# A change to a kernel

A Trainium2 kernel in raw Bass. Each change is traced through the code before it is run; then its result is given, and at the end why.

## The inputs

From the reference program:

~~~python
D_MODEL = 1024
BATCH = 1
SEQ = 4096
DEPTH = 1
D_MIX = D_MODEL
POOL_WIDTH = D_MIX // 2
RWKV_WIDTH = D_MIX - POOL_WIDTH
POOL_WINDOWS = (2, 4, 8, 16)
POOL_GROUPS = len(POOL_WINDOWS)
POOL_GROUP_DIM = POOL_WIDTH // POOL_GROUPS
RWKV_HEAD_DIM = 64
RWKV_HEADS = RWKV_WIDTH // RWKV_HEAD_DIM
DECAY_LORA = 64
ICLR_LORA = 64
GN_EPS = 64e-5
NORM_EPS = 1e-6
OFF_POOL_V = 0
OFF_POOL_G = OFF_POOL_V + POOL_WIDTH
OFF_R = OFF_POOL_G + POOL_WIDTH
OFF_K = OFF_R + RWKV_WIDTH
OFF_V = OFF_K + RWKV_WIDTH
OFF_WD = OFF_V + RWKV_WIDTH
OFF_AD = OFF_WD + DECAY_LORA
OFF_RG = OFF_AD + ICLR_LORA
D_IN_PROJ = OFF_RG + RWKV_WIDTH
SHIFT_COLS = OFF_RG - OFF_R
kernel_name = "hymba_pool_rwkv7_hybrid"
_drawn_inputs = setup_inputs
def setup_inputs(seed: int = 0) -> dict:
    key = jax.random.key(seed)
    ks = jax.random.split(key, 24)
    f = jnp.float32
    L = DEPTH
    nrm = lambda k, shp, sc: jax.random.normal(k, shp, f) * sc
    return {
        "x": jax.random.normal(ks[0], (BATCH, SEQ, D_MODEL), f),
        "c": jax.random.normal(ks[1], (BATCH, D_MODEL), f),
        "w_ada": nrm(ks[2], (L, D_MODEL, 3 * D_MODEL), D_MODEL ** -0.5),
        "b_ada": nrm(ks[3], (L, 3 * D_MODEL), 0.01),
        "norm_gain": 1.0 + nrm(ks[4], (L, D_MODEL), 0.05),
        "w_in": nrm(ks[5], (L, D_MODEL, D_IN_PROJ), D_MODEL ** -0.5),
        "pool_w": nrm(ks[6], (L, POOL_GROUPS, POOL_GROUP_DIM, POOL_GROUP_DIM), POOL_GROUP_DIM ** -0.5),
        "pool_scale": 1.0 + nrm(ks[7], (L, POOL_WIDTH), 0.1),
        "mu": jax.random.uniform(ks[8], (L, SHIFT_COLS), f),
        "w0": jax.random.uniform(ks[9], (L, RWKV_WIDTH), f, minval=-6.0, maxval=1.0),
        "w_lora_up": nrm(ks[10], (L, DECAY_LORA, RWKV_WIDTH), 0.1 * DECAY_LORA ** -0.5),
        "a0": nrm(ks[11], (L, RWKV_WIDTH), 0.1),
        "a_lora_up": nrm(ks[12], (L, ICLR_LORA, RWKV_WIDTH), 0.1 * ICLR_LORA ** -0.5),
        "k_k": 0.85 + nrm(ks[13], (L, RWKV_WIDTH), 0.05),
        "k_a": 1.0 + nrm(ks[14], (L, RWKV_WIDTH), 0.05),
        "r_k": nrm(ks[15], (L, RWKV_HEADS, RWKV_HEAD_DIM), 0.1),
        "lnx_w": 1.0 + nrm(ks[16], (L, RWKV_WIDTH), 0.05),
        "lnx_b": nrm(ks[17], (L, RWKV_WIDTH), 0.01),
        "w_out": nrm(ks[18], (L, D_MIX, D_MODEL), D_MIX ** -0.5),
        "final_gain": 1.0 + nrm(ks[19], (D_MODEL,), 0.05),
    }
def setup_inputs(seed=0):
    import zlib
    import numpy as np
    out = dict(_drawn_inputs(seed))
    spreads = {}
    factors = {'b_ada': 4.5, 'w_lora_up': 8.0, 'a0': 3.273, 'lnx_w': 3.616, 'lnx_b': 27.007}
    for name, (base, spread) in spreads.items():
        noise = np.random.default_rng([zlib.crc32(name.encode()), seed]).standard_normal(out[name].shape)
        drawn = base * np.exp(spread * noise) if base else spread * noise
        out[name] = __import__('jax').numpy.asarray(drawn.astype(out[name].dtype))
    for name, factor in factors.items():
        out[name] = (out[name] * factor).astype(out[name].dtype)
    return out
~~~

## The kernel

This version passes the check below. Parts that the changes do not touch are left out, as marked.

~~~python
from contextlib import ExitStack
import math
import concourse.bass as bass
from concourse import mybir
F32 = mybir.dt.float32
BF16 = mybir.dt.bfloat16
ALU = mybir.AluOpType
ACT = mybir.ActivationFunctionType
AX = mybir.AxisListType
P = 128
D = 1024
KT = D // P
SEQ = 4096
POOLW = 512
PT = POOLW // P
RW = 512
NP = RW // P
HD = 64
# ... lines 19 to 21 left out
EPS = 1e-6
GN_EPS = 64e-5
KK_EPS = 1e-12
# ... lines 25 to 29 left out
C = 64
NC = T2 // C
MIX = 13
POOL_COLS = 2 * POOLW
R_COLS = MIX * P + RW
# ... lines 35 to 41 left out
for _n, _k in (("b_ada", 24), ("norm_gain", 8), ("mu", 13), ("pool_scale", 4), ("w0", 4), ("a0", 4),
               ("k_k", 4), ("k_a", 4), ("r_k", 4), ("lnx_w", 4), ("lnx_b", 4), ("c", 8)):
# ... lines 44 to 46 left out
    def __init__(self, sem, per, start=0):
        self.sem, self.per, self.start = sem, per, start
# ... lines 49 to 53 left out
    def block(self, n):
        self.n, self.count = n, {}
# ... lines 56 to 61 left out
    def wait(self, signal, k, back=0):
        self.eng.wait_ge(signal.sem, signal.at(self.n, k - back * signal.per))
# ... lines 64 to 67 left out
def rows_of(view, n):
    if isinstance(n, int):
        return view[n]
    part = view[bass.ds(n, 1)]
    return part.rearrange("a p d -> (a p) d") if len(part.shape) == 3 else part.rearrange("a p j d -> (a p) j d")
def let_through(eng, gate):
    eng.sem_inc(gate, 1)
def wide(v):
    return v.unsqueeze(2).broadcast_to([P, NP, T2])
# ... lines 77 to 80 left out
def build(nc, A, out):
    h1 = nc.dram_tensor("h1_dram", (SEQ, D), F32, kind="Internal").ap()
    xt = nc.dram_tensor("xt_dram", (N2, P, KT, T2), F32, kind="Internal").ap()
    ctx = ExitStack()
    with ctx:
        def sb(name, shape, dt=F32, stack=ctx):
            return stack.enter_context(nc.sbuf_tensor(name, shape, dt))
        def sem(name, stack=ctx):
            return stack.enter_context(nc.semaphore(name))
        bank = [ctx.enter_context(nc.psum_tensor(f"bank{b}", [P, 512], F32)) for b in range(8)]
        w2 = sb("w2", [P, KT, R_COLS])
        wo2 = sb("wo2", [P, NP, D])
# ... lines 93 to 96 left out
        head_sum = sb("head_sum", [P, P])
        rk_sum = sb("rk_sum", [P, NP, P])
# ... lines 99 to 102 left out
        ones = sb("ones", [P, HD])
        restart = sb("restart", [P, NP * T2])
        fgain = sb("fgain", [P, D])
        gate_row = sb("gate_row", [P, D])
# ... lines 107 to 109 left out
        gsc = sb("gsc", [P, KT])
        sc = sb("sc", [P, 3, KT])
        omu = sb("omu", [P, MIX])
        negv = sb("negv", [P, 2, NP])
        oka = sb("oka", [P, NP])
        eps = sb("eps", [P, 3])
        def v(name, t=0, n=1):
            return vec[:, ROWS[name][0] + t:ROWS[name][0] + t + n]
        pass1 = ExitStack()
        w1 = sb("w1", [P, KT, POOL_COLS], stack=pass1)
        wo1 = sb("wo1", [P, PT, D], stack=pass1)
        poolw = sb("poolw", [P, PT, P], stack=pass1)
        w2_loaded = sem("w2_loaded")
        sp_gate = sem("sp_gate")
        pe_gate = sem("pe_gate")
# ... lines 125 to 137 stand in the diff
            x_in = sb("x_in", [P, 2, D], stack=st)
            xr = sb("xr", [P, 2, D], stack=st)
            junk = sb("junk", [P, D], BF16, stack=st)
            stat = sb("stat", [P, 3, 2], stack=st)
            xT = sb("xT", [P, KT, T1], stack=st)
            u = sb("u", [P, PT, HALO + T1], stack=st)
            gate = sb("gate", [P, PT, T1], stack=st)
            win_a = sb("win_a", [P, PT, HALO + T1], stack=st)
            win_b = sb("win_b", [P, PT, HALO + T1], stack=st)
            diff = sb("diff", [P, PT, T1], stack=st)
            yc = sb("yc", [P, PT, T1], stack=st)
# ... lines 149 to 163 left out
            xT_ready = Signal(sem("xT_ready", st), KT)
# ... lines 165 to 170 left out
            pool_ps = Signal(sem("pool_ps", st), 2)
            yc_ready = Signal(sem("yc_ready", st), 2)
            out_ps = Signal(sem("out_ps", st), 4)
            h_ready = Signal(sem("h_ready", st), 4)
            x_v = A["x"][0].rearrange("(n j p) d -> n p j d", p=P, j=2)
# ... lines 176 to 182 stand in the diff
                    def load_x(n):
                        let_through(sp, sp_gate)
                        sp.dma_start(x_in[:, :, :], rows_of(x_v, n)).then_inc(x_loaded, 16)
                    def load_residual(n):
                        let_through(sp, sp_gate)
                        for j in range(2):
                            sp.dma_start(xr[:, j], rows_of(x_t, 2 * n + j)).then_inc(xr_loaded[j], 16)
                    def store(n):
                        for j in range(2):
                            sp.wait_ge(h_ready.sem, h_ready.at(n, 2 * j + 2))
                            let_through(sp, sp_gate)
                            sp.dma_start(rows_of(h1_t, 2 * n + j), xr[:, j]).then_inc(h_stored[j], 16)
                    def store_xT(n):
                        sp.wait_ge(xT_ready.sem, xT_ready.at(n, KT))
                        let_through(sp, sp_gate)
                        for j in range(2):
                            sp.dma_start(rows_of(xt, 2 * n + j), xT[:, :, j * T2:(j + 1) * T2]).then_inc(xT_stored, 16)
                    def step(n, more):
                        if more:
                            sp.wait_ge(xT_ps.sem, xT_ps.at(n, 4))
# ... lines 203 to 205 left out
                        for j in range(2):
                            sp.wait_ge(h_stored[j], n * 16)
                        load_residual(n)
                    for name, (r0, k) in ROWS.items():
                        src = flat_in[name] if name in flat_in else A[name][0]
                        sp.dma_start(rows[r0:r0 + k, :], src.rearrange("(k p) -> k p", p=P)).then_inc(rows_in, 16)
# ... lines 212 to 220 stand in the diff
                    store_xT(0)
                    with sp.Fori(1, N1 - 1) as n:
                        step(n, True)
                    step(N1 - 1, False)
                    store(N1 - 1)
                    for j in range(2):
                        sp.wait_ge(h_stored[j], 16 * N1)
                    sp.wait_ge(xT_stored, 32 * N1)
                @block.tensor
                def _(pe):
                    s = Steps(pe, None)
                    def transposes(n, first=False):
                        s.block(n)
                        s.wait(xn_ready, 1)
                        if not first:
                            s.wait(gx_ready, PT, back=1)
                            s.wait(gate_ready, 2, back=1)
                        for b in range(4):
                            for q in range(4):
# ... lines 240 to 251 stand in the diff
                                last.then_inc(proj_ps.sem, 1)
                    def mix_groups(n, first=False):
                        s.block(n)
                        s.wait(diff_ready, PT)
                        if not first:
                            s.wait(yc_ready, 2, back=1)
                        for g in range(PT):
                            last = nc.tensor.matmul(bank[4 + g // 2][:, (g % 2) * T1:(g % 2 + 1) * T1], poolw[:, g, :],
                                                    diff[:, g, :], start=True, stop=True)
                            if g % 2:
                                last.then_inc(pool_ps.sem, 1)
                    def project_out(n, j, halves=(0, 1), first=False):
                        s.block(n)
                        s.wait(yc_ready, 2)
                        for h in halves:
# ... lines 267 to 269 left out
                                s.wait(h_ready, 3 + h, back=1)
                            for k in range(PT):
                                last = nc.tensor.matmul(bank[6 + h][:, :], yc[:, k, j * P:(j + 1) * P],
                                                        wo1[:, k, h * 512:(h + 1) * 512], start=(k == 0), stop=(k == PT - 1))
                            last.then_inc(out_ps.sem, 1)
# ... lines 275 to 280 stand in the diff
                        project_out(n - 1, 0, first=first)
                        project_out(n - 1, 1, halves=(0,))
                        if more:
                            transposes(n + 1)
                        project_out(n - 1, 1, halves=(1,))
# ... lines 286 to 313 stand in the diff
                    with pe.Fori(2, N1 - 1) as n:
                        run(n)
                    run(N1 - 1, more=False)
                    mix_groups(N1 - 1)
                    for j in range(2):
                        project_out(N1 - 1, j)
                @block.scalar
                def _(act):
                    s = Steps(act, norm_own)
                    nc.scalar.preload_act_table_set("natural_log_exp_and_others")
# ... lines 324 to 331 stand in the diff
                        act.dma_start(fgain[:, :], A["final_gain"].rearrange("(a n) -> a n", a=1).partition_broadcast(P)).then_inc(small_in, 16)
                        act.dma_start(poolw[:, :, :], A["pool_w"][0].rearrange("g i o -> i g o")).then_inc(small_in, 16)
                        act.dma_start(up[0:LORA, :], A["w_lora_up"][0]).then_inc(small_in, 16)
                        act.dma_start(up[LORA:P, :], A["a_lora_up"][0]).then_inc(small_in, 16)
                    def norm(n, first=False):
                        s.block(n)
                        act.wait_ge(x_loaded, n * 16 + 16)
                        for j in range(2):
                            s(nc.scalar.activation(junk[:, :], x_in[:, j, :], ACT.Square, accum_out=stat[:, 0, j:j + 1]))
                        s(nc.scalar.activation(stat[:, 1, :], stat[:, 0, :], ACT.Ln, scale=1.0 / D, bias=eps[:, 0:1]))
                        s(nc.scalar.activation(stat[:, 2, :], stat[:, 1, :], ACT.Exp, scale=-0.5))
# ... lines 343 to 352 stand in the diff
                        for b in range(4):
                            s.wait(xT_ps, b + 1)
                            for q in range(2):
# ... lines 356 to 361 stand in the diff
                            s(nc.scalar.activation(u[:, :, 0:HALO], ident[:, 0:PT * HALO].rearrange("p (g h) -> p g h", g=PT),
                                                   ACT.Copy, scale=0.0), halo_ready)
                        else:
                            s.wait(diff_ready, PT, back=1)
                            s(nc.scalar.activation(u[:, :, 0:HALO], u[:, :, T1:T1 + HALO], ACT.Copy), halo_ready)
                        for g in range(PT):
                            s.wait(proj_ps, g // 2 + 1)
                            s(nc.scalar.activation(u[:, g, HALO:], bank[g // 2][:, (g % 2) * T1:(g % 2 + 1) * T1], ACT.Copy), u_ready)
                        if not first:
                            s.wait(yc_ready, 2, back=1)
                        for g in range(PT):
                            s.wait(proj_ps, g // 2 + 3)
                            s(nc.scalar.activation(gate[:, g, :], bank[2 + g // 2][:, (g % 2) * T1:(g % 2 + 1) * T1], ACT.Exp,
                                                   scale=-1.0), gx_ready)
                    def sigmoid(n):
                        s.block(n)
                        s.wait(gclamp_ready, 1)
                        s(nc.scalar.activation(gate[:, :, :], gate[:, :, :], ACT.Ln, bias=1.0), gln_own)
                        s(nc.scalar.activation(gate[:, :, :], gate[:, :, :], ACT.Exp, scale=-1.0), gsig_ready)
# ... lines 381 to 391 left out
                def _(pool):
                    n = [0]
                    def link(ins):
                        n[0] += 1
                        ins.then_inc(pool_link, 1)
                        pool.wait_ge(pool_link, n[0])
                    def band(t, pattern, base, mult, op, fill):
                        link(nc.gpsimd.affine_select(out=t, in_=t, compare_op=op, fill=fill, base=base,
                                                     pattern=pattern, channel_multiplier=mult))
# ... lines 401 to 406 stand in the diff
                    link(nc.gpsimd.memset(head_sum[:, :], 0.0))
                    link(nc.gpsimd.memset(head_sum[0:HD, 0:HD], 1.0))
                    link(nc.gpsimd.memset(head_sum[HD:P, HD:P], 1.0))
                    link(nc.gpsimd.tensor_scalar(head_mean[:, :], head_sum[:, :], 1.0 / HD, None, ALU.mult))
                    link(nc.gpsimd.tensor_tensor(center[:, :], ident[:, :], head_mean[:, :], ALU.subtract))
                    link(nc.gpsimd.memset(gram_mask[:, :], 1.0))
# ... lines 413 to 416 left out
                    for w, m in ((1, pair_mask), *zip(LEVELS, level_mask)):
                        link(nc.gpsimd.memset(m[:, :], 1.0))
# ... lines 419 to 424 left out
                                band(g, [[-2 * w, HD // (2 * w)], [0, 2 * w]], -w, 1, ALU.is_ge, 0.0)
                                band(g, [[2 * w, HD // (2 * w)], [0, 2 * w]], 2 * w - 1, -1, ALU.is_ge, 0.0)
                        late = m[:, :].rearrange("p (b j) -> p b j", j=2 * w)
                        link(nc.gpsimd.memset(late[:, :, 0:1] if w == 1 else late[:, :, w:], 0.0))
# ... lines 429 to 437 stand in the diff
                            last = nc.gpsimd.memset(inv_cnt[:, g, t:t + 1], 1.0 / min(t + 1, w))
                    last.then_inc(cnt_ready, 1)
                    def windows(n, first=False):
                        s.block(n)
# ... lines 442 to 445 left out
                        for g in range(PT):
                            w = WIN[g]
                            s(nc.gpsimd.tensor_tensor(win[g][:, g:, w - 1:], src[:, g:, w - 1:], src[:, g:, w - 1 - w // 2:HALO + T1 - w // 2],
                                                      ALU.add), win_ready)
                            src = win[g]
                    windows(0, first=True)
                    for k in range(KT):
                        pool.wait_ge(gate_used, k + 1)
                        pool.dma_start(w2[:, k], w_in_v[:, k, POOL_COLS:]).then_inc(w2_loaded, 16)
# ... lines 455 to 458 left out
                def _(dve):
                    s = Steps(dve, None)
                    n_link = [0]
                    def link(ins):
                        n_link[0] += 1
                        ins.then_inc(dve_link, 1)
                        dve.wait_ge(dve_link, n_link[0])
                    dve.wait_ge(vec_ps, 1)
                    nc.vector.tensor_copy(vec[:, :], bank[5][:, 0:NROWS]).then_inc(vec_ok, 1)
                    dve.wait_ge(vec_ok, 1)
                    dve.wait_ge(consts, 1)
                    dve.wait_ge(sc_exp, 1)
# ... lines 471 to 493 stand in the diff
                                                         gate_row[:, h * 512:(h + 1) * 512], ALU.add))
                        dve.wait_ge(wo1_in, 16)
                        for k in range(PT):
                            ins = nc.vector.scalar_tensor_tensor(out=wo1[:, k, :], in0=wo1[:, k, :], scalar=v("pool_scale", k),
                                                                 in1=gate_row[:, :], op0=ALU.mult, op1=ALU.mult)
                            if k < PT - 1:
                                link(ins)
                        ins.then_inc(wo1_ok, 1)
                    def clamp(n):
                        s.block(n)
                        s.wait(gx_ready, PT)
                        s(nc.vector.tensor_scalar(gate[:, :, :], gate[:, :, :], LN_MAX, None, ALU.min), gclamp_ready)
                    def gates(n):
                        s.block(n)
                        s.wait(gsig_ready, 1)
                        for b in range(2):
                            g = gate[:, 2 * b:2 * b + 2, :].rearrange("p g t -> p (g t)")
                            s(nc.vector.tensor_tensor(g, bank[2 + b][:, :], g, ALU.mult), gate_ready)
                    def differences(n, first=False):
# ... lines 513 to 516 left out
                        for g in range(PT):
                            s.wait(win_ready, g + 1)
                            if first:
                                s(nc.vector.tensor_tensor(diff[:, g, 0:16], win[g][:, g, HALO:HALO + 16], inv_cnt[:, g, :], ALU.mult), diff_first)
                                s(nc.vector.tensor_tensor(diff[:, g, 0:16], diff[:, g, 0:16], u[:, g, HALO:HALO + 16], ALU.subtract), diff_first)
                            s(nc.vector.scalar_tensor_tensor(out=diff[:, g, lo:], in0=win[g][:, g, HALO + lo:], scalar=1.0 / WIN[g],
                                                             in1=u[:, g, HALO + lo:], op0=ALU.mult, op1=ALU.subtract), diff_ready)
                    def mixed(n):
                        s.block(n)
                        for b in range(2):
                            s.wait(pool_ps, b + 1)
                            s(nc.vector.tensor_tensor(yc[:, 2 * b:2 * b + 2, :].rearrange("p g t -> p (g t)"), bank[4 + b][:, :],
                                                      gate[:, 2 * b:2 * b + 2, :].rearrange("p g t -> p (g t)"), ALU.mult), yc_ready)
                    def residual(n, j):
# ... lines 531 to 533 left out
                        for h in range(2):
                            s.wait(out_ps, 2 * j + h + 1)
                            s(nc.vector.tensor_tensor(xr[:, j, h * 512:(h + 1) * 512], bank[6 + h][:, :],
                                                      xr[:, j, h * 512:(h + 1) * 512], ALU.add), h_ready)
# ... lines 538 to 551 left out
        with ExitStack() as st:
# ... lines 553 to 557 left out
            junk = new("junk2", [P, D], BF16)
            hstat = new("hstat", [P, 3])
            xT = [new(f"xT2{j}", [P, KT, T2]) for j in range(2)]
            mix = new("mix", [P, MIX, T2])
            prev = new("prev", [P, MIX, 1 + T2])
# ... lines 563 to 575 left out
            LA = [new(f"LA{e}", [P, NP, NC, 2, C]) for e in range(2)]
            BK = new("BK", [P, NP, NC, 2, C])
            SM = [[new(f"SM{j}{e}", [P, NP, 2, C]) for e in range(2)] for j in range(NC)]
            SV = [new(f"SV{e}", [P, NP, HD]) for e in range(2)]
            UV = [new(f"UV{e}", [P, NP, HD]) for e in range(2)]
            BT = [new(f"BT{e}", [P, NC, NP, HD]) for e in range(2)]
            AI = [new(f"AI{j}", [P, NP, HD]) for j in range(NC)]
            XX = [new(f"XX{j}", [P, 2, NP, HD]) for j in range(NC)]
            XV = [new(f"XV{j}", [P, NP, HD]) for j in range(NC)]
            R = new("R", [P, NP, HD])
            Vt = new("Vt", [P, NC, NP, HD])
            Y = new("Y", [P, NP, T2])
# ... lines 588 to 605 left out
            mix_in = signal("mix_in", MIX)
# ... lines 607 to 670 left out
            SLOTS = [(gr, q, k) for gr, (_, n, _) in enumerate(GROUPS) for q in range(n) for k in (0, KT // 2)]
# ... lines 672 to 682 left out
            with nc.Block() as block:
                @block.sync
                def _(sp):
                    def load_xT(n, par, first=False):
                        if not first:
                            sp.wait_ge(group_ps.sem, group_ps.at(n - 2, 5))
                            let_through(sp, sp_gate)
                        sp.dma_start(xT[par][:, :, :], rows_of(xt, n)).then_inc(xT_loaded[par], 16)
                    def store(n):
                        sp.wait_ge(out_ready.sem, out_ready.at(n, 1))
                        let_through(sp, sp_gate)
                        sp.dma_start(rows_of(out_t, n), hr[:, :]).then_inc(stored, 16)
                        sp.wait_ge(stored, n * 16 + 16)
                    def run(n, first, ahead, par):
                        if ahead == 2:
                            load_xT(n + 2, par)
                        if not first:
                            store(n - 1)
                            let_through(sp, sp_gate)
                        sp.dma_start(hr[:, :], rows_of(h1_t, n)).then_inc(h_loaded, 16)
                    load_xT(0, 0, True)
                    load_xT(1, 1, True)
                    sp.wait_ge(wo2_ready, 1)
                    each_block(sp, run)
                    store(N2 - 1)
                @block.tensor
                def _(pe):
# ... lines 710 to 712 left out
                    pe.wait_ge(w2_loaded, 16 * (KT + 1))
                    pe.wait_ge(zero_ready, 1)
                    def project(m, n, par, prologue=False):
                        gr, q, k0 = SLOTS[m]
                        t0, w, b = GROUPS[gr]
                        if q == 0 and k0 == 0:
                            if gr == 0:
                                pe.wait_ge(xT_loaded[par], (n - par) * 8 + 16)
                            elif gr > 1:
                                nx.wait(mix_ready, gr - 1)
                            elif not prologue:
                                s.wait(prep_ready, 1)
                        for k in range(k0, k0 + KT // 2):
                            last = nc.tensor.matmul(bank[b][:, q * P:(q + 1) * P], w2[:, k, (t0 + q) * P:(t0 + q + 1) * P], xT[par][:, k, :],
                                                    start=(k == 0), stop=(k == KT - 1))
                        if q == w - 1 and k0:
                            last.then_inc(group_ps.sem, 1)
                    def low_rank():
                        nx.wait(mix_ready, 1)
                        nx.wait(th_ready, 1)
                        for p in range(NP):
                            for i, (part, rhs) in enumerate(((slice(0, LORA), th[0:LORA, :]), (slice(LORA, P), mix[LORA:P, 12, :]))):
                                last = nc.tensor.matmul(bank[2 + i][:, p * P:(p + 1) * P], up[part, p * P:(p + 1) * P], rhs,
                                                        start=True, stop=True)
                                if p == NP - 1:
                                    last.then_inc(lora_ps.sem, 1)
                    def key_norm():
                        nx.wait(kk2_ready, 1)
                        nc.tensor.matmul(bank[4][:, :], head_sum[:, :], rn[:, :, :].rearrange(flat), start=True, stop=True)\
                            .then_inc(norm_ps.sem, 1)
                    def bonus_sum():
                        nx.wait(rk_ready, 1)
                        nx.wait(rg_ready, 1)
                        for p in range(NP):
                            last = nc.tensor.matmul(bank[1][:, p * P:(p + 1) * P], rk_sum[:, p], rk[:, p], start=True, stop=True)
                        last.then_inc(bonus_ps.sem, 1)
# ... lines 749 to 752 left out
                    def out_half(h):
                        pv.wait(y2_ready, 1)
                        for p in range(NP):
                            last = nc.tensor.matmul(bank[(4, 7)[h]][:, :], Y[:, p], wo2[:, p, h * 512:(h + 1) * 512],
                                                    start=(p == 0), stop=(p == NP - 1))
                        last.then_inc(out_ps.sem, 1)
                    def inverses(fill, other):
                        def heads(o, lhsT, rhs):
                            for p in range(NP):
                                for e in range(2):
                                    h = half(e)
                                    last = nc.tensor.matmul(o[h, p * HD:(p + 1) * HD], lhsT[h, p], rhs(h, p), start=True, stop=True)
                            return last
# ... lines 766 to 787 left out
                    def from_state(j):
# ... lines 789 to 795 left out
                        for p in range(NP):
                            for e in range(2):
                                last = nc.tensor.matmul(bank[5][half(e), p * HD:(p + 1) * HD], LA[e][:, p, j, 0], SV[e][:, p],
                                                        start=True, stop=True)
                        last.then_inc(r_ps.sem, 1)
                    def solve(j):
# ... lines 802 to 804 left out
                        for p in range(NP):
                            for e in range(2):
                                h = half(e)
                                last = nc.tensor.matmul(bank[5][h, 256 + p * HD:256 + (p + 1) * HD], XX[j][h, 1, p], R[h, p], start=True, stop=True)
                        last.then_inc(u_ps.sem, 1)
                    def state_and_output(j, first=False):
# ... lines 811 to 817 left out
                        for p in range(NP):
                            for e in range(2):
                                last = nc.tensor.matmul(bank[7][half(e), p * HD:(p + 1) * HD], BT[e][:, j, p], UV[e][:, p],
                                                        start=True, stop=True)
                        last.then_inc(s_ps.sem, 1)
                        if j:
                            s.wait(y_ready, j)
                        for p in range(NP):
                            for e in range(2):
                                o = bank[6][half(e), p * HD:(p + 1) * HD]
                                nc.tensor.matmul(o, UV[e][:, p], SM[j][e][:, p, 1], start=True, stop=False)
                                last = nc.tensor.matmul(o, SV[e][:, p], LA[e][:, p, j, 1], start=False, stop=True)
                        last.then_inc(y_ps.sem, 1)
                    def run(n, first, ahead, par):
# ... lines 832 to 836 left out
                        def fill(k=1):
                            for _ in range(k):
                                if ahead and m[0] < len(SLOTS):
                                    project(m[0], n + 1, 1 - par)
# ... lines 841 to 848 left out
                        for j in range(NC):
                            for p in range(NP):
                                for e in range(2):
                                    last = nc.tensor.matmul(bank[((2, 3), (4, 7))[j][e]][:, p * P:(p + 1) * P], BK[half(e), p, j].rearrange(flat),
                                                            LA[e][half(e), p, j].rearrange(flat), start=True, stop=True)
                                    if p == NP - 1:
                                        last.then_inc(gram_ps.sem, 1)
# ... lines 856 to 858 left out
                        for j in range(NC):
                            for p in range(NP):
                                for e in range(2):
                                    o = j * 256 + p * HD
                                    last = nc.tensor.matmul(bank[5][half(1 - e), o:o + HD], mix[:, 8 + p, j * C:(j + 1) * C],
                                                            center[:, half(e)], start=True, stop=True)
                        last.then_inc(vt_ps.sem, 1)
                        for e in range(2):
# ... lines 867 to 869 left out
                            for j in range(NC):
                                for p in range(NP):
                                    o = j * 256 + p * HD
                                    last = nc.tensor.transpose(bank[(6, 5)[e]][:, o:o + HD], BK[half(e), p, j].rearrange(flat),
                                                               ident[half(e), half(e)])
                            last.then_inc(bt_ps.sem, 1)
# ... lines 876 to 898 left out
                    for m in range(len(SLOTS)):
                        project(m, 0, 0, prologue=True)
# ... lines 901 to 909 left out
                def _(act):
# ... lines 911 to 914 left out
                    def take_group(n, gr):
# ... lines 916 to 918 left out
                        if gr == 3:
                            nx(nc.scalar.activation(rg[:, :, :].rearrange(flat), bank[b][:, :], ACT.Copy), rg_ready, hold=False)
                            return
                        for q in range(w):
                            src = bank[b][:, q * P:(q + 1) * P]
                            t = t0 + q
                            nx(nc.scalar.activation(prev[:, t, 1:], src, ACT.Copy, scale=v("mu", t)), mix_in, hold=False)
# ... lines 926 to 928 left out
                    def exp_low_rank(i):
                        hd.wait(lora_ps, i + 1)
                        for p in range(NP):
                            hd(nc.scalar.activation(sig[:, i, p], bank[2 + i][:, p * P:(p + 1) * P], ACT.Exp, scale=-1.0,
                                                    bias=negv[:, i, p:p + 1]), e_ready, hold=False)
# ... lines 934 to 937 left out
                    def key_scale():
                        hd.wait(norm_ps, 1)
                        hd(nc.scalar.activation(rn[:, :, :].rearrange(flat), bank[4][:, :], ACT.Ln, bias=eps[:, 1:2]))
# ... lines 941 to 947 left out
                    def group_scale():
                        pv.wait(var_ps, 1)
                        pv(nc.scalar.activation(rs[:, :, :].rearrange(flat), bank[6][:, :], ACT.Ln, bias=eps[:, 2:3]))
                        pv(nc.scalar.activation(rs[:, :, :], rs[:, :, :], ACT.Exp, scale=-0.5), rs_ready)
                    def residual_norm(n):
# ... lines 953 to 956 left out
                        fn(nc.scalar.activation(hstat[:, 1:2], hstat[:, 0:1], ACT.Ln, scale=1.0 / D, bias=eps[:, 0:1]))
                        fn(nc.scalar.activation(hstat[:, 2:3], hstat[:, 1:2], ACT.Exp, scale=-0.5), hn_ready)
                    def take_inverse(i):
                        for j in range(NC):
                            s.wait(xx_ps, NC * i + j + 1)
                            k = i // (LV - 1)
                            s(nc.scalar.activation(XX[j][:, k].rearrange(flat), bank[2 + j][:, 256 * k:256 * (k + 1)], ACT.Copy),
                              xx_ready, hold=False)
                    def take_u(j):
# ... lines 966 to 968 left out
                        s(nc.scalar.activation(UV[0][half(0), :, :].rearrange(flat), bank[5][half(0), 256:512], ACT.Copy), act_half, hold=False)
                        s(nc.scalar.activation(UV[1][half(1), :, :].rearrange(flat), bank[5][half(1), 256:512], ACT.Copy), u_ready)
                    def take_y(j):
                        s.wait(y_ps, j + 1)
                        s(nc.scalar.activation(Y[:, :, j * C:(j + 1) * C], bank[6][:, 0:256].rearrange("p (a b) -> p a b", b=C),
                                               ACT.Copy), y_ready)
                    def run(n, first, ahead, par):
# ... lines 976 to 981 left out
                        s(nc.scalar.activation(Vt[:, :, :, :].rearrange("p j a b -> p (j a b)"), bank[5][:, :], ACT.Copy), v_ready)
                        for b in range(2):
                            s.wait(bt_ps, b + 1)
                            s(nc.scalar.activation(BT[b][:, :, :, :].rearrange("p j a b -> p (j a b)"), bank[(6, 5)[b]][:, :], ACT.Copy), bt_ready)
# ... lines 986 to 1013 left out
                        for i, t in enumerate((SV, UV)):
                            for e in range(2):
                                o = half(1 - e)
                                s(nc.scalar.activation(t[e][o], Vt[o, 1], ACT.Copy), v1_ready, hold=False)
# ... lines 1018 to 1053 left out
                def _(pool):
                    s = Steps(pool, pool_own)
                    hd = Steps(pool, head_pool)
                    def copy(to, of, one):
                        return nc.gpsimd.tensor_tensor(to, of, one, ALU.mult)
                    def ones_of(part):
                        return ones[part, :].unsqueeze(1).broadcast_to([HD, NP, HD])
                    def head(n):
                        hd.block(n)
                        hd.wait(kk_ready, 1)
                        hd(nc.gpsimd.tensor_tensor(rn[:, :, :], kk[:, :, :], kk[:, :, :], ALU.mult), kk2_ready)
# ... lines 1065 to 1068 left out
                        for e in range(2):
                            h = half(e)
                            hd(nc.gpsimd.tensor_tensor(BK[h, :, :, 1 - e], chunks(k2[h]), chunks(egi[h]), ALU.mult),
                               kt_ready if e else head_pool)
                        hd.end("pool head")
                    def run(n, first, ahead, par):
                        s.block(n)
                        s.wait(mix_ready, 4)
                        s(copy(prev[:, :, 0:1], prev[:, :, T2:T2 + 1], ones[:, 0:MIX].unsqueeze(2)), carry_ready)
# ... lines 1078 to 1100 left out
                def _(dve):
# ... lines 1102 to 1106 left out
                    def shift(n, i):
# ... lines 1108 to 1112 left out
                        for q in range(w):
                            t = t0 + q
                            ins = nc.vector.scalar_tensor_tensor(out=mix[:, t], in0=bank[b][:, q * P:(q + 1) * P], scalar=omu[:, t:t + 1],
                                                                 in1=prev[:, t, 0:T2], op0=ALU.mult, op1=ALU.add)
                            if q == w - 1:
                                nx(ins, mix_ready)
                    def tanh():
# ... lines 1120 to 1122 left out
                        hd(nc.vector.tensor_scalar(th[0:LORA, :], th[0:LORA, :], 2.0, -1.0, ALU.mult, ALU.add), th_ready)
                    def key():
                        hd(nc.vector.tensor_tensor(kk[:, :, :], mix[:, 4:8, :], wide(v("k_k", 0, NP)), ALU.mult), kk_ready)
# ... lines 1126 to 1128 left out
                    def decay_sum():
                        hd.wait(sig_ready, 1)
                        hd(nc.vector.tensor_tensor_scan(G[:, :, :].rearrange(flat), restart[:, :], sig[:, 0].rearrange(flat), 0.0,
                                                        ALU.mult, ALU.add), G_ready)
                    def new_key():
                        hd.wait(sig_ready, 2)
                        for p in range(NP):
                            hd(nc.vector.tensor_scalar(t2[:, p], sig[:, 1, p], v("k_a", p), oka[:, p:p + 1], ALU.mult, ALU.add), hold=(p == NP - 1))
                        hd(nc.vector.tensor_tensor(k2[:, :, :], mix[:, 4:8, :], t2[:, :, :], ALU.mult), k2_ready)
                        hd(nc.vector.tensor_tensor(rk[:, :, :], mix[:, 0:4, :], k2[:, :, :], ALU.mult), rk_ready)
                    def replaced_key():
                        hd.wait(rn_ready, 1)
                        hd(nc.vector.tensor_tensor(kk[:, :, :], kk[:, :, :], rn[:, :, :], ALU.mult))
# ... lines 1142 to 1267 left out
                    dve.wait_ge(w2_loaded, 16 * (KT + 1))
                    for t in range(NP):
                        nc.vector.tensor_tensor(wo2[:, t, :], wo2[:, t, :], gate_row[:, :], ALU.mult).then_inc(set_link, 1)
# ... lines 1271 to 1308 left out
~~~

## The check

Each version is built for the chip and then run in the instruction-level simulator with its race detector on. The run must end, and the outputs must be finite and agree with the reference within bounds. A version can fail by a data race, a semaphore race, a deadlock, NaN or inf, wrong values, a read of memory that it has not written, or a refusal by the build. The simulator fills memory that was never written with NaN and refuses most reads of bytes that still belong to an earlier tile.

## Change 1, to the kernel above

~~~diff
--- before.py
+++ after.py
@@ -125,13 +125,14 @@
         w_in_v = A["w_in"][0].rearrange("(k p) n -> p k n", p=P)
         w_out_v = A["w_out"][0].rearrange("(k p) n -> p k n", p=P)
         with pass1 as st:
-            rows_in, w1_in, wo1_in, small_in = sem("rows_in", st), sem("w1_in", st), sem("wo1_in", st), sem("small_in", st)
+            rows_in, wo1_in, small_in = sem("rows_in", st), sem("wo1_in", st), sem("small_in", st)
+            w1_in = [sem(f"w1_in{k}", st) for k in range(KT)]
             ada_in = [sem(f"ada_in{k}", st) for k in range(KT)]
             ada_gate_in = [sem(f"ada_gate_in{k}", st) for k in range(KT)]
             ada_used, gate_used = sem("ada_used", st), sem("gate_used", st)
             consts, vec_ps, vec_ok = sem("consts", st), sem("vec_ps", st), sem("vec_ok", st)
             sc_exp, sc_ok, gsc_ok, wo1_ok = sem("sc_exp", st), sem("sc_ok", st), sem("gsc_ok", st), sem("wo1_ok", st)
-            mrow_ok, mod_ps = sem("mrow_ok", st), sem("mod_ps", st)
+            consts2, gate_ps, mod_ps = sem("consts2", st), sem("gate_ps", st), sem("mod_ps", st)
             mod_ok, dve_link, pool_link = sem("mod_ok", st), sem("dve_link", st), sem("pool_link", st)
             ada = A["w_ada"][0].rearrange("(k p) n -> p k n", p=P)
             flat_in = {"r_k": A["r_k"][0].rearrange("h d -> (h d)"), "c": A["c"][0]}
@@ -176,7 +177,8 @@
             x_t = A["x"][0].rearrange("(m p) d -> m p d", p=P)
             h1_t = h1.rearrange("(m p) d -> m p d", p=P)
             win = [win_a, win_b, win_a, win_b]
-            mrow = [t[:, :, :].rearrange("p g t -> p (g t)") for t in (gate, diff)]
+            ada_sum = xr[:, :, :].rearrange("p j d -> p (j d)")
+            gate_sum = yc[:, :, :].rearrange("p g t -> p (g t)")
             with nc.Block() as block:
                 @block.sync
                 def _(sp):
@@ -212,9 +214,9 @@
                     load_x(0)
                     for k in range(KT):
                         sp.dma_start(w2[:, k, 0:2 * D], ada[:, k, 0:2 * D]).then_inc(ada_in[k], 16)
+                    sp.wait_ge(mod_ps, 1)
                     load_residual(0)
                     for k in range(KT):
-                        sp.wait_ge(ada_used, k + 1)
                         sp.dma_start(w2[:, k, 0:D], ada[:, k, 2 * D:3 * D]).then_inc(ada_gate_in[k], 16)
                     sp.wait_ge(xT_ps.sem, xT_ps.at(0, 4))
                     load_x(1)
@@ -240,12 +242,15 @@
                                 k, j = 2 * b + q // 2, q % 2
                                 last = nc.tensor.transpose(bank[b][:, q * P:(q + 1) * P], x_in[:, j, k * P:(k + 1) * P], ident[:, :])
                             last.then_inc(xT_ps.sem, 1)
-                    def project(n, part):
-                        s.block(n)
-                        if part == 0:
+                    def project(n, part, first=False):
+                        s.block(n)
+                        if part == 0 and not first:
                             s.wait(xT_ready, KT)
                         for t in range(part * PT, (part + 1) * PT):
                             for k in range(KT):
+                                if first and t == 0:
+                                    s.wait(xT_ready, max(k + 1, 2))
+                                    pe.wait_ge(w1_in[k], 16)
                                 last = nc.tensor.matmul(bank[t // 2][:, (t % 2) * T1:(t % 2 + 1) * T1], w1[:, k, t * P:(t + 1) * P],
                                                         xT[:, k, :], start=(k == 0), stop=(k == KT - 1))
                             if t % 2:
@@ -275,6 +280,12 @@
                     def run(n, first=False, more=True):
                         project(n, 0)
                         mix_groups(n - 1, first)
+                        if first:
+                            pe.wait_ge(gate_used, KT)
+                            for h in range(2):
+                                last = nc.tensor.matmul(bank[6 + h][:, :], ones[:, 0:1].broadcast_to([P, P]), gate_sum[:, h * 512:(h + 1) * 512],
+                                                        start=True, stop=True)
+                            last.then_inc(gate_ps, 1)
                         project(n, 1)
                         if first:
                             pe.wait_ge(wo1_ok, 1)
@@ -286,28 +297,13 @@
                     pe.wait_ge(rows_in, 16 * len(ROWS))
                     pe.wait_ge(consts, 1)
                     nc.tensor.transpose(bank[5][:, 0:NROWS], rows[0:NROWS, :], ident[0:NROWS, 0:NROWS]).then_inc(vec_ps, 1)
-                    pe.wait_ge(sc_ok, 1)
-                    for k in range(KT):
-                        pe.wait_ge(ada_in[k], 16)
-                        for q in range(4):
-                            last = nc.tensor.matmul(bank[4 + q][0:1, :], sc[:, 2, k:k + 1], w2[:, k, q * 512:(q + 1) * 512],
-                                                    start=(k == 0), stop=(k == KT - 1))
-                        last.then_inc(ada_used, 1)
                     transposes(0, first=True)
-                    pe.wait_ge(mrow_ok, 4)
+                    pe.wait_ge(ada_used, KT)
                     for j in range(16):
-                        last = nc.tensor.matmul(bank[5][:, j:j + 1], mrow[j // 8][0:1, (j % 8) * P:(j % 8 + 1) * P], ones[0:1, 0:1],
-                                                start=True, stop=True)
+                        last = nc.tensor.matmul(bank[5][:, j:j + 1], ada_sum[:, j * P:(j + 1) * P], ones[:, 0:1], start=True, stop=True)
                     last.then_inc(mod_ps, 1)
-                    pe.wait_ge(w1_in, 16 * KT)
-                    project(0, 0)
+                    project(0, 0, first=True)
                     project(0, 1)
-                    for k in range(KT):
-                        pe.wait_ge(ada_gate_in[k], 16)
-                        for h in range(2):
-                            last = nc.tensor.matmul(bank[6 + h][:, :], sc[:, 2, k:k + 1].broadcast_to([P, P]),
-                                                    w2[:, k, h * 512:(h + 1) * 512], start=(k == 0), stop=(k == KT - 1))
-                        last.then_inc(gate_used, 1)
                     transposes(1)
                     pe.wait_ge(small_in, 80)
                     run(1, first=True)
@@ -324,8 +320,6 @@
                     act.wait_ge(vec_ok, 1)
                     nc.scalar.activation(sc[:, 0, :], v("c", 0, 8), ACT.Exp, scale=-1.0).then_inc(sc_exp, 1)
                     act.wait_ge(consts, 1)
-                    for k in range(KT):
-                        act.dma_start(w1[:, k, :], w_in_v[:, k, 0:POOL_COLS]).then_inc(w1_in, 16)
                     def late_loads():
                         act.dma_start(wo1[:, :, :], w_out_v[:, 0:PT, :]).then_inc(wo1_in, 16)
                         act.dma_start(gate_row[:, :], A["b_ada"][:, 2 * D:3 * D].partition_broadcast(P)).then_inc(small_in, 16)
@@ -343,10 +337,9 @@
                         s(nc.scalar.activation(x_in[:, 0, :], x_in[:, 0, :], ACT.Copy, scale=stat[:, 2, 0:1]))
                         s(nc.scalar.activation(x_in[:, 1, :], x_in[:, 1, :], ACT.Copy, scale=stat[:, 2, 1:2]), xn_ready)
                         if first:
-                            late_loads()
-                            act.wait_ge(ada_used, KT)
-                            for q in range(2):
-                                nc.scalar.activation(mrow[1][0:1, q * 512:(q + 1) * 512], bank[6 + q][0:1, :], ACT.Copy).then_inc(mrow_ok, 1)
+                            act.wait_ge(ada_in[KT - 3], 16)
+                            for k in range(KT):
+                                act.dma_start(w1[:, k, :], w_in_v[:, k, 0:POOL_COLS]).then_inc(w1_in[k], 16)
                             act.wait_ge(gsc_ok, 1)
                         else:
                             act.wait_ge(xT_stored, n * 32)
@@ -356,6 +349,8 @@
                                 k = 2 * b + q
                                 s(nc.scalar.activation(xT[:, k, :], bank[b][:, q * T1:(q + 1) * T1], ACT.Identity,
                                                        scale=gsc[:, k:k + 1], bias=mod[:, k:k + 1]), xT_ready, hold=False)
+                        if first:
+                            late_loads()
                     def evacuate(n, first=False):
                         s.block(n)
                         if first:
@@ -401,6 +396,10 @@
                     link(nc.gpsimd.memset(ident[:, :], 0.0))
                     band(ident[:, :], [[-1, P]], 0, 1, ALU.not_equal, 1.0)
                     link(nc.gpsimd.memset(ones[:, :], 1.0))
+                    for j, e in enumerate((EPS, KK_EPS, GN_EPS)):
+                        link(nc.gpsimd.memset(eps[:, j:j + 1], e))
+                    nc.gpsimd.memset(eps[:, 0:1], EPS).then_inc(consts, 1)
+                    pool.wait_ge(mod_ok, 1)
                     link(nc.gpsimd.memset(ident64[:, :], 0.0))
                     band(ident64[:, :], [[-1, HD]], 0, 1, ALU.not_equal, 1.0)
                     band(ident64[:, :], [[-1, HD]], -HD, 1, ALU.not_equal, 1.0)
@@ -429,9 +428,7 @@
                         link(nc.gpsimd.tensor_tensor(m[:, :], m[:, :], ident64[:, :], ALU.add))
                     link(nc.gpsimd.memset(restart[:, :], 1.0))
                     link(nc.gpsimd.memset(restart[:, :].rearrange("p (c t) -> p c t", t=C)[:, :, 0:1], 0.0))
-                    for j, e in enumerate((EPS, KK_EPS, GN_EPS)):
-                        link(nc.gpsimd.memset(eps[:, j:j + 1], e))
-                    nc.gpsimd.memset(eps[:, 0:1], EPS).then_inc(consts, 1)
+                    nc.gpsimd.memset(restart[:, 0:1], 0.0).then_inc(consts2, 1)
                     s = Steps(pool, win_own)
                     for g, w in enumerate(WIN):
                         for t in range(16):
@@ -471,23 +468,34 @@
                     link(nc.vector.tensor_scalar_add(sc[:, 0, :], sc[:, 0, :], 1.0))
                     link(nc.vector.reciprocal(sc[:, 1, :], sc[:, 0, :]))
                     nc.vector.tensor_tensor(sc[:, 2, :], sc[:, 1, :], v("c", 0, 8), ALU.mult).then_inc(sc_ok, 1)
-                    link(nc.vector.tensor_scalar(omu[:, :], v("mu", 0, MIX), -1.0, 1.0, ALU.mult, ALU.add))
-                    link(nc.vector.tensor_scalar(negv[:, 0, :], v("w0", 0, NP), -1.0, None, ALU.mult))
-                    link(nc.vector.tensor_scalar(negv[:, 1, :], v("a0", 0, NP), -1.0, None, ALU.mult))
-                    link(nc.vector.tensor_scalar(oka[:, :], v("k_a", 0, NP), -1.0, 1.0, ALU.mult, ALU.add))
-                    for p in range(NP):
-                        link(nc.vector.tensor_scalar(rk_sum[:, p], head_sum[:, :], v("r_k", p), None, ALU.mult))
-                    dve.wait_ge(ada_used, KT)
-                    for q in range(2):
-                        nc.vector.tensor_copy(mrow[0][0:1, q * 512:(q + 1) * 512], bank[4 + q][0:1, :]).then_inc(mrow_ok, 1)
+                    def weigh(to, loaded, cols, used):
+                        for k in range(KT):
+                            dve.wait_ge(loaded[k], 16)
+                            w = w2[:, k, 0:cols]
+                            if k:
+                                dve.wait_ge(used, k)
+                                nc.vector.scalar_tensor_tensor(out=to, in0=w, scalar=sc[:, 2, k:k + 1], in1=to, op0=ALU.mult,
+                                                               op1=ALU.add).then_inc(used, 1)
+                            else:
+                                nc.vector.tensor_scalar(to, w, sc[:, 2, k:k + 1], None, ALU.mult).then_inc(used, 1)
+                    dve.wait_ge(sc_ok, 1)
+                    weigh(ada_sum, ada_in, 2 * D, ada_used)
                     dve.wait_ge(mod_ps, 1)
                     nc.vector.tensor_tensor(mod[:, :], bank[5][:, 0:16], v("b_ada", 0, 16), ALU.add).then_inc(mod_ok, 1)
                     dve.wait_ge(mod_ok, 1)
                     link(nc.vector.tensor_scalar_add(gsc[:, :], mod[:, 8:16], 1.0))
                     nc.vector.tensor_tensor(gsc[:, :], gsc[:, :], v("norm_gain", 0, KT), ALU.mult).then_inc(gsc_ok, 1)
+                    link(nc.vector.tensor_scalar(omu[:, :], v("mu", 0, MIX), -1.0, 1.0, ALU.mult, ALU.add))
+                    link(nc.vector.tensor_scalar(negv[:, 0, :], v("w0", 0, NP), -1.0, None, ALU.mult))
+                    link(nc.vector.tensor_scalar(negv[:, 1, :], v("a0", 0, NP), -1.0, None, ALU.mult))
+                    link(nc.vector.tensor_scalar(oka[:, :], v("k_a", 0, NP), -1.0, 1.0, ALU.mult, ALU.add))
+                    dve.wait_ge(consts2, 1)
+                    for p in range(NP):
+                        link(nc.vector.tensor_scalar(rk_sum[:, p], head_sum[:, :], v("r_k", p), None, ALU.mult))
                     dve.wait_ge(cnt_ready, 1)
                     def out_weights():
-                        dve.wait_ge(gate_used, KT)
+                        weigh(gate_sum, ada_gate_in, D, gate_used)
+                        dve.wait_ge(gate_ps, 1)
                         dve.wait_ge(small_in, 80)
                         for h in range(2):
                             link(nc.vector.tensor_tensor(gate_row[:, h * 512:(h + 1) * 512], bank[6 + h][:, :],
~~~

### Trace

1. The hunks in order.
   - Semaphores: `w1_in` becomes eight, `mrow_ok` goes, `consts2` and `gate_ps` come.
   - Views: `mrow` (over `gate` and `diff`) goes. `ada_sum` covers `xr` [P,2048] and `gate_sum` covers `yc` [P,1024].
   - SP: one `mod_ps` wait replaces the per-k `ada_used` waits.
   - PE `project`: `first` adds per-k waits at t=0.
   - PE `run`: gate matmuls into banks 6 and 7 after `mix_groups(0)`.
   - PE prologue: the ada matmuls and gate matmuls go; the 16 mod matmuls into bank 5 read `ada_sum`.
   - ACT: w1 loads move into `norm(0)`, and `late_loads` moves after the xT evacuation.
   - Pool: `eps` and `consts` come earlier, then a `mod_ok` wait; `consts2` follows `restart`.
   - DVE: `weigh` is added, the small constants move after `gsc_ok`, and `out_weights` calls `weigh`.

2. Arithmetic of `weigh`. For k=0, `to` = w2[:,0]·sc[:,2,0]. For k=1..7, `to` = w2[:,k]·sc[:,2,k] + `to`. Row p of slice k is model row 128k+p, so summing `to` over partitions completes the contraction. For mod, lhsT = `ada_sum[:, j*P:(j+1)*P]` and rhs = `ones[:, 0:1]` put column j·128+m at partition m, column j of bank 5. This is the layout that `mod[:, :]` adds to `b_ada`. For the gate, a stationary operand of ones [128,128] gives every output row the full column sum, which is what a broadcast `gate_row` needs. Values agree up to fp32 order.

3. Shapes and legality. `w2[:, k, 0:2*D]` takes 2048 of R_COLS = 13·128+512 = 2176 columns. `gate_sum` spans PT·T1; from `h*512` with `(g % 2) * T1` filling a 512-column bank, T1 = 256 and the span is 1024. The matmul outputs are 1 and 512 fp32 columns, within one bank. DVE operands all start at partition 0. No SBUF tensor is added. Net new semaphores are 8 (+7 for `w1_in`, +1 otherwise); the full total is not printed.

4. Is the DVE chain ordered within itself? `dve.wait_ge(used, k)` precedes step k, and each step increments `used` by 1, so step 7 starts at 7 and ends at 8. Before the chain, `dve.wait_ge(sc_ok, 1)` covers `sc[:, 2]`. Both chains are RAW-safe without relying on queue order.

5. Who else writes `xr` while it holds `ada_sum`? `load_residual(0)` now comes after `sp.wait_ge(mod_ps, 1)`. That increment sits on the sixteenth mod matmul, and the Trainium skill's TensorE page states that matmuls complete in program order, so all sixteen reads are done. The same wait covers w2: PE passed `ada_used` = 8 first, so every DVE read of the ada slices ended before `w2[:, k, 0:D]` is overwritten.

6. The later w2 load: Pool waits `gate_used` ≥ k+1 before loading slice k. `gate_used` is now incremented by DVE step k, which reads exactly that slice, and the chain increments in order. The reading and the overwriting are separated.

7. PE removed waits: `sc_ok`, `ada_in`, `mrow_ok`. The only PE reader of their data was the removed code. Bank 5 still holds the `vec` transpose until DVE copies it; the mod matmuls wait `ada_used` = 8, which DVE reaches only after that copy. `ident` and `ones` are both linked before `consts`, and PE waits `consts` ≥ 1.

8. `project(0, 0, first=True)`: can bank 0 be written while ACT still reads it? Transposes put k=2b and 2b+1 in bank b. ACT drains bank 0 at `xT_ready` 1 and 2. For t=0, k=0 the wait is max(1,2)=2, so both reads are done before the start matmul. k=1 waits 2, k=2 waits 3, k=7 waits 8. t=1 (bank 0) and t=2 (bank 1) follow all eight, as does `project(0, 1)` into banks 2 and 3. Each group finishes its eight k before the next group's start matmul in that bank, so the cleared bits hurt nothing.

9. w1: `pe.wait_ge(w1_in[k], 16)` for every k at t=0 with one semaphore per DMA. Counts cannot be filled by another transfer. All later projects follow on PE.

10. ACT in `norm(0)`: `ada_in[5]` ≥ 16 depends only on SP loads issued with no wait on ACT. Then `gsc_ok` depends on `mod_ps`, hence on `transposes(0)` (needs `xn_ready`, already incremented) and `ada_used`. SP does wait `mod_ps`, but only after all ada loads. No circle arises. `late_loads` still issues five `small_in` DMAs, 80 in total.

11. Pool: `eps` is written before `consts`, so Ln's bias is ready. Pool's wait on `mod_ok` needs DVE, which needs only `consts`, already given. Then head_sum precedes `consts2`, and `rk_sum` on DVE waits `consts2`. The DVE constants moved later are omu, negv, oka and rk_sum; the printed uses are all in the second pass. `inv_cnt` keeps `cnt_ready`.

12. Gate matmul position. PE waits `gate_used` = 8 after `mix_groups(0)`, which needs `diff_ready` of block 0, and after `project(1,0)`, which through `transposes(1)` needs `gate_ready` of block 0. So on DVE, `out_weights` must stand after `differences(0)` and `gates(0)`; otherwise its `gate_ps` wait would never be met. It must also stand before `mixed(0)`, since `gate_sum` is `yc`. The DVE call order is among the left-out lines 538 to 551, so this is not provable. PE asks for `wo1_ok` only after `project(1, 1)` and just before `project_out(0)`, which fits a late call, and `out_weights` being a function rather than inline code fits too.

13. Given that order, `mixed(0)` writes `yc` only after `gate_ps`, on the last gate matmul. Does `evacuate(1)` enter? It waits `yc_ready` of block 0 before writing `gate`, but `project(1, 1)` needs xT and, for banks 2 and 3, evacuated transposes only; PE does not wait on it before `wo1_ok`. Banks 6 and 7 have no earlier tenant, DVE reads them after `gate_ps`, and PE's next write there follows `wo1_ok`.

14. Weighing. No printed line yields a fault. The riskiest new access is DVE's use of `yc` as `gate_sum`, closed by `dve.wait_ge(gate_ps, 1)` provided the unseen call stands between `gates(0)`/`differences(0)` and `mixed(0)`; a wrong place would deadlock. Second is bank 0 in the first project, closed by `max(k + 1, 2)`. The forecast is a pass, with deadlock as the main residual risk.

Verdict before the run: it passes the check (chance of passing: 80 in 100).

### Result

The version passed the check. It also gave the right result on a Trainium2 chip.

## Why change 1 passed

A near version failed with a data race:

~~~text
PsumBankConflict: PSUM bank conflict (core 0): PE WRITE(bank0) and the earlier Activation READ(bank0) both use PSUM bank 0, partitions 0-31, and nothing orders them: the earlier instruction is Activation instruction #17 and engine PE is only synchronized with Activation instructions through #16.
Prior Instruction I-744 : ACT Activation out=[dt.float32@xT_set+256:[[2048, 128], [1, 256]]] in=[dt.float32@bank0_set+256:[[512, 128], [1, 256]], dt.float32@mod_set+1:[[16, 128], [1, 1]], dt.float32@gsc_set+1:[[8, 128], [1, 1]], 0] func=ActivationFunctionType.Identity  update:S[xT_ready]++1
[cut]
~~~

From that version to this one:

~~~diff
--- before.py
+++ after.py
@@ -250,5 +250,5 @@
                             for k in range(KT):
                                 if first and t == 0:
-                                    s.wait(xT_ready, k + 1)
+                                    s.wait(xT_ready, max(k + 1, 2))
                                     pe.wait_ge(w1_in[k], 16)
                                 last = nc.tensor.matmul(bank[t // 2][:, (t % 2) * T1:(t % 2 + 1) * T1], w1[:, k, t * P:(t + 1) * P],
~~~

The tightest place is bank 0 at the first projection. `transposes` puts k=0 and k=1 in bank 0. ACT evacuates them with two activations, each incrementing `xT_ready`, the second reading columns 256 to 511. PE's first matmul, t=0, k=0, writes columns 0 to 255 of that bank. Change 1 drops the wait for all eight slices before `project(0, 0, first=True)`, so only the per-k wait remains.

`s.wait(xT_ready, max(k + 1, 2))` holds that first matmul until both reads of bank 0 are done. From k=1 on, k+1 is already at least 2; at k=7 the wait is 8, which covers banks 1 to 3 for the later groups.

The near version waited `k + 1`, so 1 at k=0. Its message names that pair: the Activation read at `bank0_set+256` is instruction #17, while PE was synchronized only through #16. The two differing lines differ only at k=0.

The deciding rule comes from the Trainium skill's PSUM page and agrees with the message: two engines may not access one bank and 32-partition quadrant at the same time, even at disjoint columns. The passing version also gave the right result on the chip.

The trace in hindsight. The forecast was right. Step 8 decided it: "max(1,2)=2, so both reads are done before the start matmul" is the exact protection that the near version lacked.

Step 14's "a wrong place would deadlock" is false in general. That holds before `gates(0)` or `differences(0)`. Between `mixed(0)` and `clamp(1)`, `pool_ps` has already been met and nothing hangs; `weigh` would overwrite `yc` instead. After `residual(0, 0)` it would deadlock again, since that waits `out_ps` and PE waits `wo1_ok` before `project_out(0, 0)`.

Step 7's "PE removed waits: `sc_ok`, `ada_in`, `mrow_ok`" omits `ada_gate_in`, now waited by DVE's `weigh`, and the `w1_in` total, which step 9 covers.

Step 11's "which needs only `consts`" holds of Pool's signals alone. Before `mod_ok` DVE also waits `vec_ps`, `sc_exp`, `ada_in` and `mod_ps`; in the printed lines none of these needs more of Pool than `consts`, so no circle arises.

Steps 12 to 14 rested on the left-out call order of `out_weights`; the pass shows that the order works.

To carry over. When a whole-buffer wait before a matmul is replaced by per-slice waits, check that the first wait covers every other engine's read of the whole PSUM bank the matmul writes, disjoint columns included.
